# A change to a kernel

A Trainium2 kernel in raw Bass. Each change is traced through the code before it is run; then its result is given, and at the end why.

## The inputs

From the reference program:

~~~python
D_MODEL = 1024
BATCH = 1
SEQ = 512
DEPTH = 2
DEC_BATCH = 8
DEC_SEQ = 4
PAST_LEN = 2048
PAGE_SIZE = 128
N_META = 16
BLOCK = 128
META_PAD = BLOCK - N_META
CHUNK_A = 128
CHUNK_C = 64
H_A = 4
DK_A = 128
DV_A = 128
H_B = 8
DH_B = 64
H_C = 4
DK_C = 128
DV_C = 256
GATE_RANK = 16
GATE_TAU = 16.0
SB_BIAS_INIT = -6.5
D_FF = 4 * D_MODEL
N_EVEN = (DEPTH + 1) // 2
N_ODD = DEPTH // 2
MIX_EVEN = H_A * DV_A + H_B * DH_B
MIX_ODD = H_C * DV_C
EVEN_SPLITS = (H_A * DK_A, H_A * DK_A, H_A * DV_A, H_A * DV_A, H_A, H_A, H_B * DH_B, H_B * DH_B, H_B * DH_B)
ODD_SPLITS = (H_C * DK_C, H_C * DK_C, H_C * DV_C, H_C * DV_C, GATE_RANK)
EVEN_IN = sum(EVEN_SPLITS)
ODD_IN = sum(ODD_SPLITS)
EPS = 1e-6
kernel_name = "hybrid_mlstm_stickbreak_gla_decode_step"
f32 = jnp.float32
_drawn_inputs = setup_inputs
def setup_inputs(seed: int = 0) -> dict:
    key = jax.random.key(seed)
    ks = jax.random.split(key, 24)
    n_pages = PAST_LEN // PAGE_SIZE
    n_pool = (DEC_BATCH * n_pages * 5) // 4
    nrm = jax.random.normal
    page_table = jax.random.permutation(ks[8], n_pool)[:DEC_BATCH * n_pages].reshape(DEC_BATCH, n_pages).astype(jnp.int32)
    b_gate_even = jnp.concatenate([0.1 * nrm(ks[12], (N_EVEN, H_A)), 3.0 + 0.1 * nrm(ks[13], (N_EVEN, H_A))], axis=-1)
    return {
        "x_prompt": nrm(ks[0], (BATCH, SEQ, D_MODEL), f32),
        "x_sample": nrm(ks[1], (DEC_BATCH, DEC_SEQ, D_MODEL), f32),
        "cache_sb_k": nrm(ks[2], (N_EVEN, n_pool, PAGE_SIZE, H_B, DH_B), f32),
        "cache_sb_v": nrm(ks[3], (N_EVEN, n_pool, PAGE_SIZE, H_B, DH_B), f32),
        "state_mlstm_c": nrm(ks[4], (N_EVEN, DEC_BATCH, H_A, DK_A, DV_A), f32),
        "state_mlstm_n": nrm(ks[5], (N_EVEN, DEC_BATCH, H_A, DK_A), f32),
        "state_mlstm_m": nrm(ks[6], (N_EVEN, DEC_BATCH, H_A), f32),
        "state_gla_s": 0.1 * nrm(ks[7], (N_ODD, DEC_BATCH, H_C, DK_C, DV_C), f32),
        "page_table": page_table,
        "meta_tokens": nrm(ks[9], (N_META, D_MODEL), f32),
        "norm_gains": 1.0 + 0.02 * nrm(ks[10], (DEPTH, 4, D_MODEL), f32),
        "w_in_even": nrm(ks[11], (N_EVEN, D_MODEL, EVEN_IN), f32) * D_MODEL ** -0.5,
        "b_gate_even": b_gate_even,
        "b_sb_even": SB_BIAS_INIT + 0.3 * nrm(ks[23], (N_EVEN, H_B), f32),
        "g_head_even": 1.0 + 0.02 * nrm(ks[14], (N_EVEN, H_A * DV_A), f32),
        "w_out_even": nrm(ks[15], (N_EVEN, MIX_EVEN, D_MODEL), f32) * MIX_EVEN ** -0.5,
        "w_in_odd": nrm(ks[16], (N_ODD, D_MODEL, ODD_IN), f32) * D_MODEL ** -0.5,
        "w_gate_up_odd": nrm(ks[17], (N_ODD, GATE_RANK, H_C * DK_C), f32) * GATE_RANK ** -0.5,
        "b_gate_up_odd": 0.1 * nrm(ks[18], (N_ODD, H_C * DK_C), f32),
        "g_head_odd": 1.0 + 0.02 * nrm(ks[19], (N_ODD, H_C * DV_C), f32),
        "w_out_odd": nrm(ks[20], (N_ODD, MIX_ODD, D_MODEL), f32) * MIX_ODD ** -0.5,
        "w_up": nrm(ks[21], (DEPTH, D_MODEL, D_FF), f32) * D_MODEL ** -0.5,
        "w_down": nrm(ks[22], (DEPTH, D_FF, D_MODEL), f32) * D_FF ** -0.5,
    }
def setup_inputs(seed=0):
    import zlib
    import numpy as np
    out = dict(_drawn_inputs(seed))
    spreads = {}
    factors = {}
    for name, (base, spread) in spreads.items():
        noise = np.random.default_rng([zlib.crc32(name.encode()), seed]).standard_normal(out[name].shape)
        drawn = base * np.exp(spread * noise) if base else spread * noise
        out[name] = __import__('jax').numpy.asarray(drawn.astype(out[name].dtype))
    for name, factor in factors.items():
        out[name] = (out[name] * factor).astype(out[name].dtype)
    return out
~~~

## The kernel

This version passes the check below. Parts that the changes do not touch are left out, as marked.

~~~python
from contextlib import ExitStack
import numpy as np
import concourse.bass as bass
from concourse import mybir
D = 1024
P = 128
KB = D // P
SEQ, N_META, DEC_B, DEC_T = 512, 16, 8, 4
N_SAMP = DEC_B * DEC_T
N_TOK = SEQ + N_SAMP + N_META
HALF = N_TOK // 2
N_TILE = SEQ // P
SAMP0, META0 = SEQ, SEQ + N_SAMP
T4 = N_SAMP + N_META
H_A, H_B, H_C = 4, 8, 4
DH_B = 64
DV_C = 256
# ... lines 18 to 20 left out
N_EVEN_BLK = 28
QA, KA, VA, OA, QB, KBB, VB = range(0, 28, 4)
N_ODD_BLK = 24
QC, KC, VC, RC = 0, 4, 8, 16
# ... lines 25 to 31 left out
C_ID, C_ONE, C_U, C_NEG, C_NEG4, C_SBM, C_SEL, C_SEQM = 0, 128, 256, 384, 512, 560, 688, 1200
C_NEWM = 1208
C_HEAD, C_QRY = C_NEWM + 32, C_NEWM + 40
C_END = C_QRY + DEC_T
# ... lines 36 to 70 left out
class Own:
    def __init__(self, eng, sem):
        self.eng, self.sem, self.n, self.loop, self.per = eng, sem, 0, 0, 0
    def link(self, ins):
        self.n += 1
        ins.then_inc(self.sem, 1)
        self.eng.wait_ge(self.sem, self.loop + self.n)
    def start(self, i, per):
        self.loop, self.per, self.n0 = i * per, per, self.n
    def end(self, trips):
        assert self.n - self.n0 == self.per, f"steps per iteration: {self.n - self.n0}"
        self.n, self.loop = self.n0 + trips * self.per, 0
def build(nc, x, weights, w_gate, w_gdn, w_gup, k_cache, v_cache, pages, c_in, gla_in, m_in, gains, g_even, g_odd,
# ... lines 84 to 88 left out
    with ctx:
# ... lines 90 to 94 left out
        ROW = N_TOK * 4
# ... lines 96 to 113 left out
        pj = at("pj", o_pj, [P, N_EVEN_BLK, N_TOK])
# ... lines 115 to 117 left out
        cst = at("cst", o_c, [P, C_END])
        gn = at("gn", o_s, [P, 2, 4, KB])
        gev = at("gev", o_s + 256, [P, H_A])
        god = at("god", o_s + 288, [P, 8])
# ... lines 122 to 127 left out
        one, eps = one_eps[:, 0:1], one_eps[:, 1:2]
# ... lines 129 to 133 left out
        ident = cst[:, C_ID:C_ID + P]
        ones = cst[:, C_ONE:C_ONE + P]
        after = cst[:, C_U:C_U + P]
        strict = cst[:, C_SBM:C_SBM + P]
        ps = ctx.enter_context(nc.psum_tensor("ps", [P, 8, 512], f32))
# ... lines 139 to 208 left out
        own = None
# ... lines 210 to 215 left out
        S = {n: sem(n) for n in NAMES}
# ... lines 217 to 219 left out
        CREDIT = 16
# ... lines 221 to 238 left out
        COLS = [slice(0, HALF), slice(HALF, N_TOK)]
# ... lines 240 to 362 left out
                            dve.tensor_tensor(y, ps[:, 4 * h + d, 0:HALF], y, ALU.add).then_inc(S["d_dve"], 1)
# ... lines 364 to 369 left out
        def norm_act(act, n, src, split=None, after=None, first=False):
# ... lines 371 to 395 left out
        def prenorm_dve(dve, n, L, g, q):
            for h in range(2):
                dve.wait_ge(S["n_rs"], 2 * n + h + 1)
                for k in range(KB):
                    ins = dve.scalar_tensor_tensor(xn[:, k, COLS[h]], hT[:, k, COLS[h]], gn[:, L, g, k:k + 1],
# ... lines 401 to 408 left out
        def postnorm_dve(dve, n, L, g):
            for h in range(2):
                dve.wait_ge(S["n_rs"], 2 * n + h + 1)
                for k in range(KB):
                    ins = dve.scalar_tensor_tensor(xn[:, k, COLS[h]], pj[:, k, COLS[h]], gn[:, L, g, k:k + 1],
# ... lines 414 to 509 left out
        def head_dve(dve, i):
            one_ = lambda b: pj[:, bass.ds(i + b, 1), :].rearrange("p a n -> p (a n)")
# ... lines 512 to 519 left out
        def heads(eng, turn, own_steps=None):
# ... lines 521 to 527 left out
        def mlstm_dve(dve):
            def turn(i, last):
# ... lines 530 to 584 left out
                dve.scalar_tensor_tensor(pj[:, bass.ds(i, 1), SEQ:N_TOK].rearrange("p a n -> p (a n)"),
                                         ps[:, 2, 256:256 + T4], ghc[:, 0:1], so[:, SEQ:N_TOK], ALU.mult, ALU.mult)\
                   .then_inc(S["m_mix"], 1)
                dve.wait_ge(S["m_mix"], i + 2)
# ... lines 589 to 591 left out
        def mlstm_act(act):
            def turn(i, last):
# ... lines 594 to 598 left out
                act.wait_ge(S["m_mix"], i + 1)
# ... lines 600 to 602 left out
                act.activation(so[:, :], so[:, :], ACT.Ln, bias=one[:, 0:1]).then_inc(S["m_a"], 1)
                act.wait_ge(S["m_a"], i * 3 + 2)
                act.activation(so[:, :], so[:, :], ACT.Exp, scale=-1.0).then_inc(S["m_so"], 1)
                act.wait_ge(S["m_hn"], i + 1)
                for c in range(5):
                    act.activation(sT[:, 0:P], hn[:, c, :], ACT.Square, accum_out=ssq[:, c:c + 1]).then_inc(S["m_sq"], 1)
                    act.wait_ge(S["m_sq"], i * 5 + (c + 1))
                act.activation(rs5[:, :], ssq[:, :], ACT.Ln, bias=eps[:, 0:1], scale=1.0 / P).then_inc(S["m_a"], 1)
                act.wait_ge(S["m_a"], i * 3 + 3)
                act.activation(rs5[:, :], rs5[:, :], ACT.Exp, scale=-0.5).then_inc(S["m_rs"], 1)
            heads(act, turn)
        def start_pe(pe, i):
# ... lines 615 to 621 left out
            pe.transpose(ps[0:T4, 2, P:2 * P], tile(v, 4), ident).then_inc(S["m_tr"], 1)
# ... lines 623 to 633 left out
        def mlstm_pe(pe):
            q = qkv[:, 0, :]
            tile = lambda a, c: a[:, P * c:P * c + (P if c < 4 else T4)]
            def turn(i, last):
                pe.wait_ge(S["m_mix"], i + 1)
# ... lines 639 to 667 left out
                pe.transpose(ps[:, 2, 256:256 + T4], hn[0:T4, 4, :], ident[0:T4, 0:T4]).then_inc(S["m_yt"], 1)
            start_pe(pe, 0)
            heads(pe, turn)
        def new_pe(pe):
# ... lines 672 to 678 left out
            pe.matmul(ps[0:N_SAMP, 5, 0:256], after[0:N_SAMP, 0:N_SAMP], spn[:, :], start=True, stop=True).then_inc(S["d_A"], 1)
# ... lines 680 to 683 left out
        def softplus_act(act, src, dst, s, k0):
            act.activation(dst, src, ACT.Abs).then_inc(s, 1)
            act.wait_ge(s, k0 + 1)
            act.activation(dst, dst, ACT.Exp, scale=-1.0).then_inc(s, 1)
# ... lines 688 to 690 left out
        def new_act(act):
# ... lines 692 to 694 left out
            act.activation(zn[:, :], zn[:, :], ACT.Exp).then_inc(S["d_e"], 1)
        def new_dve(dve):
            own.link(dve.memset(qbd[:, :, :, :], 0.0))
            for r, c in ((0, 0), (64, 4)):
                ins = dve.tensor_copy(qbd[r:r + 64, :, :, c:c + 4],
# ... lines 700 to 702 left out
            ins.then_inc(S["d_q"], 1)
# ... lines 704 to 708 left out
            for p in range(4):
                ins = dve.scalar_tensor_tensor(v3(col(zn, p)), v3(ps[0:N_SAMP, 5, 64 * p:64 * p + 64]), DH_B ** -0.5,
                                               bsr[0:N_SAMP, 8 * p:8 * p + 8].rearrange("p (o c) -> p o c", o=1)
                                               .to_broadcast([N_SAMP, DEC_B, 8]), ALU.mult, ALU.add)
            ins.then_inc(S["d_zs"], 1)
# ... lines 714 to 718 left out
            for p in range(4):
                ins = dve.tensor_tensor(v4(col(spn, p)), v4(col(spn, p)), msk, ALU.mult)
            ins.then_inc(S["d_sp"], 1)
            dve.wait_ge(S["d_A"], 1)
            dve.tensor_tensor(zn[:, :], zn[:, :], ps[0:N_SAMP, 5, 0:256], ALU.subtract).then_inc(S["d_t"], 1)
            dve.wait_ge(S["d_e"], 1)
            for p in range(4):
                ins = dve.tensor_tensor(v4(col(zn, p)), v4(col(zn, p)), msk, ALU.mult)
            ins.then_inc(S["d_w"], 1)
# ... lines 728 to 732 left out
        def load_group(sp_, cache, buf, ready, used, i, u, g):
# ... lines 734 to 736 left out
            for a in range(PG):
# ... lines 738 to 741 left out
                sp_.dma_start(buf[g][:, a].rearrange("p b n -> p (b n)") if buf is kbuf else buf[g][:, a],
                              cache[bass.ds(page, 1), :, :].rearrange("a p n -> (a p) n")).then_inc(ready[g], 16)
# ... lines 744 to 750 left out
        def qk_pe(pe, i, u):
            pe.wait_ge(S["b_q"], i * 2 + (u + 1))
            for g in range(4):
# ... lines 754 to 758 left out
                mm.then_inc(S["k_used"], 1)
# ... lines 760 to 769 left out
        def pv_pe(pe, i, u):
            pe.wait_ge(S["b_w"], i * 2 + (u + 1))
            pe.wait_ge(S["b_ev"], i * 2 + (u + 1))
            for g in range(4):
# ... lines 774 to 777 left out
                mm.then_inc(S["v_used"], 1)
# ... lines 779 to 785 left out
        def page_z_act(act, i, u):
            act.wait_ge(S["k_used"], i * 8 + (4 * u + 8))
            act.activation(zr[:, :], ps[:, 5, :], ACT.Identity, bias=bcol[:, 0:1], scale=DH_B ** -0.5)\
               .then_inc(S["b_zr"], 1)
        def page_act(act, i, u):
            act.wait_ge(S["b_z"], i * 2 + (u + 1))
            if u:
                act.wait_ge(S["v_used"], i * 8 + 4 * u)
            softplus_act(act, ps[:, 6, :].rearrange("p (a c) -> p a c", c=ROWN), lg[:, u % 2], S["b_x"],
                         i * 4 + 2 * u).then_inc(S["b_l"], 1)
        def page_exp(act, i, u):
            act.wait_ge(S["b_t"], i * 2 + (u + 1))
            act.activation(lg[:, u % 2], lg[:, u % 2], ACT.Exp).then_inc(S["b_w"], 1)
        def page_z_dve(dve, i, u):
# ... lines 800 to 808 left out
            dve.tensor_tensor_scan(f2(ssg), f2(smk), f2(sg), 0.0, ALU.mult, ALU.add).then_inc(S["b_sp"], 1)
# ... lines 810 to 813 left out
        def own_heads_dve(dve, i, u):
            dve.wait_ge(S["v_used"], i * 8 + (4 * u + 8))
            dve.tensor_tensor(outm[:, :].rearrange("p (h d) -> p h d", d=DH_B), ps[:, 7, :]
                              .rearrange("p (h d) -> p h d", d=DH_B),
                              cst[:, C_HEAD:C_HEAD + H_B].rearrange("p (h o) -> p h o", o=1)
                              .to_broadcast([P, H_B, DH_B]), ALU.mult).then_inc(S["b_om"], 1)
        def page_out(dve, i, u):
            for r, c in ((0, 0), (64, 4)):
                ins = dve.tensor_tensor(pj[r:r + 64, QB:QB + 4, bass.ds(i * (2 * DEC_T) + (SAMP0 + DEC_T * u), DEC_T)],
# ... lines 823 to 825 left out
            ins.then_inc(S["b_ev"], 1)
# ... lines 827 to 830 left out
        def pair_dve(dve, i, u):
            blk = lambda b: pj[:, bass.ds(i + (b + u // 2), 1), :].rearrange("p a n -> p (a n)")
# ... lines 833 to 835 left out
            for j in range(2):
                r = 64 * j
                ins = dve.tensor_copy(qz[r:r + 64, j, :],
                                      pj[r:r + 64, bass.ds(i + (QB + u // 2), 1), :].rearrange("p a n -> p (a n)"))
            ins.then_inc(S["a_in"], 1)
        def values_pe(pe, i, u):
            if u:
                pe.wait_ge(S["b_ev"], i * 2 + (u + 1))
            for c in range(4):
                pe.transpose(ps[:, 4, P * c:P * c + P], vF[:, P * c:P * c + P], ident)
            pe.transpose(ps[0:N_META, 7, 384:512], vF[:, META0:N_TOK], ident).then_inc(S["v_tr"], 1)
# ... lines 847 to 862 left out
        def pz_act(act, i, u):
# ... lines 864 to 866 left out
            for dst, src in ((z[:, 0:512], ps[:, 0, :]), (z[:, 512:896], ps[:, 1, 0:384]), (z[:, 896:WZ], ps[:, 2, 0:384])):
                ins = act.activation(dst, src, ACT.Identity, scale=c, bias=bh[:, j:j + 1])
            for dst, src in ((z[0:N_META, META], ps[0:N_META, 3, :]), (z[0:N_META, METAQ], ps[0:N_META, 1, 384:400])):
                ins = act.activation(dst, src, ACT.Identity, scale=c, bias=bh[0:N_META, j:j + 1])
            ins.then_inc(S["a_x2"], 1)
# ... lines 872 to 888 left out
        def suffixes_pe(pe, i, j):
            pe.wait_ge(S["a_sp"], i * 2 + (j + 1))
            for k in range(4):
                b, c = ZB[k]
                pe.matmul(ps[:, b, c:c + WID[k]], after, sp[:, KOFF[k]:KOFF[k] + WID[k]], start=True, stop=k == 3)
                for l in range(k + 1, 4):
                    o_ = P * (l - k)
# ... lines 896 to 902 left out
        def psub_dve(dve, i, j):
            dve.wait_ge(S["a_A"], i * 2 + (j + 1))
            for dst, src in (((slice(0, P), slice(0, 512)), ps[:, 0, :]), ((slice(0, P), slice(512, 896)), ps[:, 1, 0:384]),
                             ((slice(0, P), slice(896, WZ)), ps[:, 2, 0:384]), ((slice(0, N_META), META), ps[0:N_META, 3, :]),
                             ((slice(0, N_META), METAQ), ps[0:N_META, 1, 384:400])):
                ins = dve.tensor_tensor(lz[dst], z[dst], src, ALU.subtract)
            ins.then_inc(S["a_t"], 1)
        def pexp_act(act, i, j):
            act.wait_ge(S["a_t"], i * 2 + (j + 1))
            for r, c in FULL:
                ins = act.activation(lz[r, c], lz[r, c], ACT.Exp)
            ins.then_inc(S["a_e"], 1)
# ... lines 915 to 926 left out
        def pout_dve(dve, i, j):
            dve.wait_ge(S["b_o"], i * 2 + (j + 1))
            r = slice(64 * j, 64 * j + 64)
            blk = pj[r, bass.ds(i + QB, 1), :].rearrange("p a n -> p (a n)")
            dve.tensor_scalar(blk[:, 0:SEQ], ps[r, 4, :], 1.0, None, ALU.mult)
            dve.tensor_scalar(blk[:, META0:N_TOK], ps[r, 7, 64:64 + N_META], 1.0, None, ALU.mult).then_inc(S["a_o"], 1)
        def turns(eng, step, own_steps=None):
# ... lines 934 to 942 left out
        def load_keys(sp_):
# ... lines 944 to 947 left out
            def step(i, u, last):
                for g in range(4 if not last else 0):
                    load_k(sp_, i, u + 1, g)
# ... lines 951 to 956 left out
        def attn_pe(pe):
            def step(i, u, last):
                suffixes_pe(pe, i, u)
                suffix_pe(pe, i, u)
                if not last:
                    qk_pe(pe, i, u + 1)
                    pz_pe(pe, i, u + 1)
                pv_prompt_pe(pe, i, u)
                if not last:
                    tr_pe(pe, i, u + 1)
                pv_pe(pe, i, u)
                out_pe(pe, i, u)
                if u == 1 and not last:
                    values_pe(pe, i, u + 1)
# ... lines 971 to 975 left out
        def attn_act(act):
            def step(i, u, last):
                pexp_act(act, i, u)
                page_exp(act, i, u)
                if not last:
                    page_z_act(act, i, u + 1)
                    pz_act(act, i, u + 1)
                    psoft_act(act, i, u + 1)
                    page_act(act, i, u + 1)
# ... lines 985 to 990 left out
        def attn_dve(dve):
            def step(i, u, last):
                if not last:
                    qs_dve(dve, i, u + 1)
                if u == 1 and not last:
                    pair_dve(dve, i, u + 1)
                psub_dve(dve, i, u)
                page_sub(dve, i, u)
                pmask_dve(dve, i, u)
                own_heads_dve(dve, i, u)
                pout_dve(dve, i, u)
                page_out(dve, i, u)
                if u == 1 and not last:
                    values_dve(dve, i, u + 1)
                if not last:
                    psp_dve(dve, i, u + 1)
                    page_z_dve(dve, i, u + 1)
# ... lines 1008 to 1020 left out
        X = [at("X0", o_M, [P, H_C, N_TOK]), at("X1", o_M + 4 * ROW, [P, H_C, N_TOK])]
# ... lines 1022 to 1024 left out
        AT = at("AT", o, [P, 5, H_C, P]); o += 5 * H_C * P * 4
        sfin = at("sfin", o, [P, H_C, DV_C])
        gmk = at("gmk", o, [P, 8, P], i32); o += 4096
        gm4 = at("gm4", o, [T4, 5, T4], i32); o += 960
        el = at("el", o, [P, H_C, 13]); o += 224
# ... lines 1030 to 1033 left out
        ATh = at("ATh", o, [P, 5, P]); o += 2560
        KT = at("KT", o, [P, 5, P]); o += 2560
        VT = at("VT", o, [P, 5, DV_C]); o += 5120
        Ss = at("Ss", o, [P, 5, DV_C]); o += 5120
        gqm = at("gqm", o, [P, 416]); o += 1664
        elh = at("elh", o, [P, 13]); o += 64
        gos = at("gos", o, [P, 2]); o += 32
        gsq = at("gsq", o, [P, 5]); o += 32
        grs = at("grs", o, [P, 5]); o += 32
        assert o <= o_M + 16 * ROW
        o = o_pj
        gq = at("gq", o, [P, N_TOK]); o += ROW
        gk = at("gk", o, [P, N_TOK]); o += ROW
        gv = at("gv", o, [P, 2, N_TOK]); o += 2 * ROW
        sr = at("sr", o, [P, 2, N_TOK]); o += 2 * ROW
        gkm = at("gkm", o, [N_SAMP, DEC_B, P]); o += 4096
        assert o <= o_pj + 8 * ROW
        on = at("on", o_pj + 24 * ROW, [P, 5, DV_C])
# ... lines 1052 to 1055 left out
        s0b = at("s0b", o_xn, [P, 2, DEC_B, DV_C])
# ... lines 1057 to 1071 left out
        def lgate_pe(pe):
            for h in range(H_C):
                pe.matmul(ps[:, 3, T4 * h:T4 * h + T4], wgu[:, P * h:P * h + P], gd[:, SEQ:N_TOK], start=True, stop=True)
            for h in range(H_C):
# ... lines 1076 to 1078 left out
        def lgate_act(act):
            act.wait_ge(S["g_lg"], 1)
            for h in range(H_C):
                ins = act.activation(lgn[:, h, SEQ:N_TOK], ps[:, 3, T4 * h:T4 * h + T4], ACT.Identity, scale=-1.0,
                                     bias=bgu[:, h:h + 1])
            ins.then_inc(S["g_nb"], 1)
            for h in range(H_C):
                ins = act.activation(lgn[:, h, 0:SEQ], ps[:, 4 + h, :], ACT.Identity, scale=-1.0, bias=bgu[:, h:h + 1])
            ins.then_inc(S["g_a"], 1)
# ... lines 1088 to 1090 left out
        def softgate_dve(dve):
            dve.wait_ge(S["g_l"], 1)
            dve.scalar_tensor_tensor(flat(lgp[:, :, :]), flat(lgn[:, :, :]), 0.0, flat(lgp[:, :, :]), ALU.max, ALU.add)\
               .then_inc(S["g_sp"], 1)
        def gla_pre_act(act):
            for l, w in enumerate(LEVELS[:-1]):
                act.wait_ge(S["g_ex"], l + 1)
                e = E[:, :, 0:SEQ] if w > 8 else E[:, :, :]
                act.activation(e, e, ACT.Exp, scale=1.0 / TAU).then_inc(S["g_E"], 1)
            act.wait_ge(S["g_x"], 7)
            act.activation(E[:, :, :], cum[:, :, :], ACT.Exp, scale=-1.0 / TAU).then_inc(S["g_E"], 1)
            act.wait_ge(S["g_ex"], 8)
            act.activation(E[:, :, :], E[:, :, :], ACT.Exp, scale=1.0 / TAU).then_inc(S["g_E"], 1)
            for a, b, c in ((0, 4, cum[:, :, P - 1:SEQ:P]), (4, 12, cum[:, :, SAMP0 + DEC_T - 1:META0:DEC_T]),
                            (12, 13, cum[:, :, N_TOK - 1:N_TOK])):
                act.activation(el[:, :, a:b], c, ACT.Exp, scale=-1.0 / TAU).then_inc(S["g_el"], 1)
        def level_exp_dve(dve, l):
            w = LEVELS[l]
            if w > 8:
# ... lines 1110 to 1112 left out
                shape = [P, H_C, SEQ // (2 * w), w]
            else:
# ... lines 1115 to 1117 left out
                shape = [P, H_C * N_TOK // (2 * w), w]
            if l:
                dve.wait_ge(S["g_x"], l)
            r = sl(cum[:, :, :], ref).to_broadcast(shape)
            dve.tensor_tensor(sl(E[:, :, :], lo), sl(cum[:, :, :], lo), r, ALU.subtract)
            dve.tensor_tensor(sl(E[:, :, :], hi), r, sl(cum[:, :, :], hi), ALU.subtract).then_inc(S["g_ex"], 1)
            def scale():
                x = X[l % 2]
                q, k = pj[:, QC:QC + 4, :], pj[:, KC:KC + 4, :]
# ... lines 1127 to 1131 left out
            return scale
        def level_pick(dve, l):
            if l:
                dve.wait_ge(S["g_c"], UNITS.index((l, 0)))
            for c in range(5):
# ... lines 1137 to 1140 left out
                if c < 4:
                    dve.copy_predicated(AT[:, c, :, :], gmk[:, l:l + 1, :].to_broadcast([P, H_C, P]),
                                        ps[:, u % 8, :].rearrange("p (h n) -> p h n", n=P)).then_inc(S["g_c"], 1)
                else:
                    dve.copy_predicated(AT[0:T4, 4, :, 0:T4], gm4[:, l - 3:l - 2, :].to_broadcast([T4, H_C, T4]),
                                        ps[0:T4, u % 8, 0:H_C * T4].rearrange("p (h n) -> p h n", n=T4)).then_inc(S["g_c"], 1)
        def levels_pe(pe):
            for u, (l, c) in enumerate(UNITS):
# ... lines 1149 to 1154 left out
                for h in range(H_C):
                    k, q = (X[l % 2][:, h, cols],) * 2 if l < 7 else (pj[:, KC + h, cols], pj[:, QC + h, cols])
                    mm = pe.matmul(ps[0:n, u % 8, h * n:h * n + n], k, q, start=True, stop=True)
                mm.then_inc(S["g_p"], 1)
        def gla_pre_dve(dve):
# ... lines 1160 to 1162 left out
            for h in range(H_C):
                own.link(dve.tensor_tensor_scan(cum[:, h, :], rst[:, :], lgp[:, h, :], 0.0, ALU.mult, ALU.add))
            own.link(dve.memset(AT[:, :, :, :], 0.0))
            dve.tensor_scalar(pj[:, QC:QC + 4, :], pj[:, QC:QC + 4, :], float(P) ** -0.5, None, ALU.mult)
            for l in range(7):
                scale = level_exp_dve(dve, l)
                if l:
                    level_pick(dve, l - 1)
                scale()
            level_pick(dve, 6)
            dve.wait_ge(S["g_E"], 8)
            level_pick(dve, 7)
            own.link(dve.tensor_tensor(X[0][:, :, :], pj[:, QC:QC + 4, :], E[:, :, :], ALU.mult))
            ch = lambda a: a[:, :, 0:SEQ].rearrange("p h (c t) -> p h c t", t=P)
            sm = lambda a: a[:, :, SAMP0:META0].rearrange("p h (s t) -> p h s t", t=DEC_T)
            dve.tensor_tensor(ch(E), ch(cum), ch(cum)[:, :, :, P - 1:P].to_broadcast([P, H_C, 4, P]), ALU.subtract)
            dve.tensor_tensor(sm(E), sm(cum), sm(cum)[:, :, :, DEC_T - 1:DEC_T].to_broadcast([P, H_C, DEC_B, DEC_T]), ALU.subtract)
            dve.tensor_tensor(E[:, :, META0:N_TOK], cum[:, :, META0:N_TOK],
                              cum[:, :, N_TOK - 1:N_TOK].to_broadcast([P, H_C, N_META]), ALU.subtract).then_inc(S["g_ex"], 1)
            dve.wait_ge(S["g_E"], 9)
            own.link(dve.tensor_tensor(X[1][:, :, :], pj[:, KC:KC + 4, :], E[:, :, :], ALU.mult))
            dve.wait_ge(S["g_el"], 3)
# ... lines 1185 to 1309 stand in the diff
        @block.sync
        def _(sp_):
            for half in range(2):
                sp_.dma_start(hT[:, 4 * half:4 * half + 4, :], x[:, 4 * half:4 * half + 4, :]).then_inc(S["xld"], 16)
            for dst, src in ((cst[:, :], const), (gn[:, :, :, :], gains), (gev[:, :], g_even), (god[:, :], g_odd),
                             (bgu[:, :], b_gup), (bsb[:, :], b_sb), (bsr[:, :], b_sbrow), (bcol[:, :], b_sbcol), (bg[:, :], b_gate),
                             (ptab[:, :], pages), (mst[:, :], m_in), (wg[:, :, :], w_gate)):
                sp_.dma_start(dst, src).then_inc(S["cld"], 16)
            load_pairs(sp_, 0, SLAB0["out0"] + 2)
            sp_.wait_ge(S["cld"], 16 * N_CONST)
            sp_.wait_ge(S["pj_done"], 4 * S_EVEN + CREDIT)
            load_keys(sp_)
            sp_.wait_ge(S["b_ev"], 9)
# ... lines 1323 to 1325 left out
        def _(pool):
# ... lines 1327 to 1329 left out
            pool.wait_ge(S["pj_done"], 4 * S_EVEN + CREDIT)
            pool.dma_start(c0[:, :, :, :], c_in).then_inc(S["c0ld"], 16)
            pool.wait_ge(S["pj_act"], 2 * S_EVEN + CREDIT)
            pool.wait_ge(S["pj_dve"], 2 * S_EVEN + CREDIT)
            for b in range(2):
                pool.dma_start(kv_out[:, 4 * b:4 * b + 4, :], pj[:, KBB + 4 * b:KBB + 4 * b + 4, :]).then_inc(S["out"], 16)
# ... lines 1336 to 1348 left out
            pool.wait_ge(S["pj_done"], 4 * (PJ0["odd"] + S_ODD) + CREDIT)
# ... lines 1350 to 1352 left out
            for j in range(2):
                pool.dma_start(s0b[:, j, :, :], gla_in[j]).then_inc(SLD[j], 16)
            for h in range(H_C):
                pool.wait_ge(S["h_s0"], h + 1)
                pool.dma_start(s_sample[h], s0b[:, h % 2, :, :]).then_inc(S["sst"], 16)
                pool.wait_ge(S["sst"], 16 * h + 16)
                if h + 2 < H_C:
                    pool.dma_start(s0b[:, h % 2, :, :], gla_in[h + 2]).then_inc(SLD[h % 2], 16)
            pool.dma_start(s_prompt.rearrange("h p n -> p h n"), sfin[:, :, :]).then_inc(S["sst"], 16)
            pool.wait_ge(S["sst"], 16 * (H_C + 1))
            pool.sem_inc(S["sfree"], 1)
            for h in range(2):
                pool.wait_ge(S["n_h"], 7 + h)
                pool.dma_start(y_out[:, :, COLS[h]], hT[:, :, COLS[h]]).then_inc(S["out"], 16)
# ... lines 1367 to 1373 stand in the diff
            norm_pe(pe, 0)
            gates_pe(pe)
            pe.wait_ge(S["n_lo"], 2)
            proj_pe(pe, "even")
            rows_pe(pe)
            mlstm_pe(pe)
            new_pe(pe)
            attn_pe(pe)
            pe.wait_ge(S["n_lo"], 4)
            proj_pe(pe, "out0")
            norm_pe(pe, 1)
            norm_pe(pe, 2)
            pe.wait_ge(S["n_lo"], 6)
# ... lines 1387 to 1404 left out
        def _(act):
# ... lines 1406 to 1414 left out
            act.wait_ge(S["b_ev"], 9)
            split_mix_act(act, 1, ((0, 0), (QB, 4)))
            proj_act(act, "out0")
            pj_all(act, "out0")
            norm_act(act, 1, pj[:, 0:8, :])
            norm_act(act, 2, hT, split=1, after=0)
            mlp_act(act, 0)
            act.wait_ge(S["d_dve"], 128 + CREDIT)
            norm_act(act, 3, pj[:, 0:8, :])
            norm_act(act, 4, hT, split=2, after=2)
            gdown_act(act)
            lgate_act(act)
            proj_act(act, "odd", beside=softgate_act)
# ... lines 1428 to 1434 stand in the diff
            pj_all(act, "out1")
            norm_act(act, 5, pj[:, 0:8, :])
            norm_act(act, 6, hT, split=3, after=4)
            mlp_act(act, 1)
            act.wait_ge(S["d_dve"], 256 + CREDIT)
            norm_act(act, 7, pj[:, 0:8, :])
        @block.vector
        def _(dve):
            nonlocal own
            own = Own(dve, S["dve"])
            dve.memset(one[:, :], 1.0)
            dve.memset(eps[:, :], EPS)
# ... lines 1447 to 1467 left out
            split_mix_dve(dve, 4, ((VC, 0), (VC + 4, 4)))
# ... lines 1469 to 1476 left out
_OUTS = [(P, KB, N_TOK), (P, 8, N_TOK), (P, H_A, P + 1), (P, H_A, DEC_B, P + 1), (H_A, 1), (H_A, DEC_B),
         (H_C, P, DV_C), (H_C, P, DEC_B, DV_C)]
def lay_out(i):
# ... lines 1480 to 1491 left out
    tok = np.concatenate([i["x_prompt"][0], i["x_sample"].reshape(N_SAMP, D), i["meta_tokens"]])
# ... lines 1493 to 1499 left out
    return {
# ... lines 1501 to 1517 left out
        "b_sbrow": np_(np.broadcast_to(np.repeat(i["b_sb_even"][0], DEC_T), (P, 32))),
        "b_sbcol": np_(np.tile(np.repeat(i["b_sb_even"][0], DEC_T), 4)[:, None]),
# ... lines 1520 to 1522 left out
        "masks4": level_masks(T4, (np.arange(T4) < N_SAMP).astype(int), (8, 4, 2, 1, 0)),
    }
def kernel(**inputs):
# ... lines 1526 to 1541 left out
    prompt = lambda a: np.concatenate([a[META0:], a[:SEQ]]).reshape(1, 1, N_META + SEQ, H_B, DH_B)
    samp = lambda a: a[SAMP0:META0].reshape(1, DEC_B, DEC_T, H_B, DH_B)
    cp, cs = cp.transpose(1, 0, 2), cs.transpose(2, 1, 0, 3)
    out = (y[:SEQ].reshape(1, SEQ, D), y[SAMP0:META0].reshape(DEC_B, DEC_T, D), prompt(k), prompt(v),
# ... lines 1546 to 1548 left out
~~~

## The check

Each version is built for the chip and then run in the instruction-level simulator with its race detector on. The run must end, and the outputs must be finite and agree with the reference within bounds. A version can fail by a data race, a semaphore race, a deadlock, NaN or inf, wrong values, a read of memory that it has not written, or a refusal by the build. The simulator fills memory that was never written with NaN and refuses most reads of bytes that still belong to an earlier tile. The race detector takes semaphore waits and drains, with what follows from them, as order. Queue order serves between TensorE's matmuls and transposes, except in the row-tile case below; on another engine it does not order a compute instruction's write after an earlier compute instruction's read, whatever the distance. It also counts as data races, when nothing orders them, two engines on one PSUM bank and 32-partition quadrant, reads included; two matmuls from different row tiles of one tiling mode into one bank and quadrant; and two Pool instructions in which different Q7 cores both read or both write the same 16 partitions, the cores being counted from each operand's start partition. A wait on an engine's compute instruction covers its earlier compute instructions. Most reads of SBUF or PSUM bytes last written under another tensor's name are refused, padding included.

## Change 1, to the kernel above

~~~diff
--- before.py
+++ after.py
@@ -1185,125 +1185,149 @@
             own.link(dve.memset(gqm[:, :], 0.0))
             own.link(dve.memset(gsq[:, :], 1.0))
             dve.memset(on[:, :, :], 0.0)
+        def gla_turns(eng, step, own_steps=None):
+            with eng.Fori(0, H_C // 2 - 1) as i:
+                if own_steps:
+                    own.start(i, own_steps)
+                for u in range(2):
+                    step(i, u, False)
+                if own_steps:
+                    own.end(H_C // 2 - 1)
+            for u in range(2):
+                step(H_C // 2 - 1, u, u == 1)
+        one_ = lambda a: a.rearrange("p a n -> p (a n)")
+        def gla_head_dve(dve, i, u):
+            hd = bass.ds(i * 2 + u, 1)
+            dve.tensor_scalar(gq[:, :], one_(X[0][:, hd, :]), 1.0, None, ALU.mult)
+            dve.tensor_copy(gk[:, :], one_(X[1][:, hd, :]))
+            dve.tensor_copy(ATh[:, :, :], AT[:, :, hd, :].rearrange("p c h n -> p c (h n)"))
+            dve.tensor_copy(gv[:, :, :], pj[:, bass.ds(i * 4 + (VC + 2 * u), 2), :])
+            own.link(dve.tensor_copy(elh[:, :], one_(el[:, hd, :])))
+            dve.tensor_copy(gqm[:, :].rearrange("p (s c) -> p s c", c=52)[:, :, 0:4],
+                            gq[:, SAMP0:META0].rearrange("p (s t) -> p s t", t=DEC_T)).then_inc(S["h_cp"], 1)
+        def gla_evac_dve(dve, i, u):
+            dve.wait_ge(S["h_tr"], i * 2 + (u + 1))
+            dve.tensor_scalar(KT[:, 0:4, :], ps[:, 0, :].rearrange("p (c n) -> p c n", n=P), 1.0, None, ALU.mult)
+            own.link(dve.tensor_copy(KT[0:T4, 4, :], ps[0:T4, 1, 0:P]))
+            dve.tensor_copy(VT[:, 0:2, :], ps[:, 2, :].rearrange("p (c n) -> p c n", n=DV_C))
+            dve.tensor_copy(VT[:, 2:4, :], ps[:, 3, :].rearrange("p (c n) -> p c n", n=DV_C))
+            dve.tensor_copy(VT[0:T4, 4, :], ps[0:T4, 1, P:P + DV_C])
+            dve.tensor_tensor(gkm[:, :, :], KT[0:N_SAMP, 4:5, :].to_broadcast([N_SAMP, DEC_B, P]),
+                              cst[0:N_SAMP, C_SEQM:C_SEQM + DEC_B].rearrange("p (s o) -> p s o", o=1)
+                              .to_broadcast([N_SAMP, DEC_B, P]), ALU.mult).then_inc(S["h_kv"], 1)
         def gla_dve(dve):
-            with dve.Fori(0, H_C // 2) as i:
-                own.start(i, 20)
-                for j in range(2):
-                    n = i * 2 + (j + 1)
-                    hd = i * 2 + j
-                    one_ = lambda a: a.rearrange("p a n -> p (a n)")
-                    dve.tensor_scalar(gq[:, :], one_(X[0][:, bass.ds(hd, 1), :]), 1.0, None, ALU.mult)
-                    dve.tensor_copy(gk[:, :], one_(X[1][:, bass.ds(hd, 1), :]))
-                    dve.tensor_copy(ATh[:, :, :], AT[:, :, bass.ds(hd, 1), :].rearrange("p c h n -> p c (h n)"))
-                    dve.tensor_copy(gv[:, :, :], pj[:, bass.ds(i * 4 + (VC + 2 * j), 2), :])
-                    dve.tensor_copy(elh[:, :], one_(el[:, bass.ds(hd, 1), :]))
-                    own.link(dve.tensor_copy(gos[:, :], god[:, bass.ds(i * 4 + 2 * j, 2)]))
-                    dve.tensor_copy(gqm[:, :].rearrange("p (s c) -> p s c", c=52)[:, :, 0:4],
-                                    gq[:, SAMP0:META0].rearrange("p (s t) -> p s t", t=DEC_T)).then_inc(S["h_cp"], 1)
-                    dve.wait_ge(S["h_tr"], n)
-                    dve.tensor_copy(KT[:, 0:4, :], ps[:, 0, :].rearrange("p (c n) -> p c n", n=P))
-                    own.link(dve.tensor_copy(KT[0:T4, 4, :], ps[0:T4, 1, 0:P]))
-                    dve.tensor_copy(VT[:, 0:2, :], ps[:, 2, :].rearrange("p (c n) -> p c n", n=DV_C))
-                    dve.tensor_copy(VT[:, 2:4, :], ps[:, 3, :].rearrange("p (c n) -> p c n", n=DV_C))
-                    dve.tensor_copy(VT[0:T4, 4, :], ps[0:T4, 1, P:P + DV_C])
-                    dve.tensor_tensor(gkm[:, :, :], KT[0:N_SAMP, 4:5, :].to_broadcast([N_SAMP, DEC_B, P]),
-                                      cst[0:N_SAMP, C_SEQM:C_SEQM + DEC_B].rearrange("p (s o) -> p s o", o=1)
-                                      .to_broadcast([N_SAMP, DEC_B, P]), ALU.mult).then_inc(S["h_kv"], 1)
-                    dve.wait_ge(S["h_kvs"], n)
-                    own.link(dve.tensor_copy(Ss[:, 0, :], ps[:, 4, 0:DV_C]))
-                    for c in range(4):
-                        b, o_ = divmod(c + 1, 2)
-                        own.link(dve.scalar_tensor_tensor(Ss[:, c + 1, :], Ss[:, c, :], elh[:, c:c + 1],
-                                                          ps[:, 4 + b, o_ * DV_C:(o_ + 1) * DV_C], ALU.mult, ALU.add))
-                    dve.tensor_copy(sfin[:, bass.ds(hd, 1), :], Ss[:, 4:5, :]).then_inc(S["h_S"], 1)
-                    dve.wait_ge(S["h_t4"], n)
-                    for s in range(DEC_B):
-                        b, o_ = SKV[s]
-                        ins = dve.scalar_tensor_tensor(s0b[:, j, s, :], s0b[:, j, s, :], elh[:, 4 + s:5 + s],
-                                                       ps[:, b, o_:o_ + DV_C], ALU.mult, ALU.add)
-                    ins.then_inc(S["h_s0"], 1)
-                    dve.wait_ge(S["h_rs"], n)
-                    for c in range(4):
-                        ins = dve.tensor_scalar(on[:, c, :], ps[:, 4 + c // 2, (c % 2) * DV_C:(c % 2 + 1) * DV_C],
-                                                grs[:, c:c + 1], None, ALU.mult)
-                    dve.tensor_scalar(on[0:T4, 4, :], ps[0:T4, 1, 0:DV_C], grs[0:T4, 4:5], None, ALU.mult)\
-                       .then_inc(S["h_y"], 1)
-                    dve.wait_ge(S["h_sg"], n)
-                    own.link(dve.tensor_tensor(sr[:, :, :], sr[:, :, :], pj[:, bass.ds(i * 4 + (RC + 2 * j), 2), :], ALU.mult))
-                    dve.wait_ge(S["h_yt"], n)
-                    for b in range(2):
-                        blk = one_(pj[:, bass.ds(i * 4 + (VC + 2 * j + b), 1), :])
-                        own.link(dve.scalar_tensor_tensor(blk[:, 0:SEQ], ps[:, 6 + b, :], gos[:, b:b + 1], sr[:, b, 0:SEQ],
-                                                 ALU.mult, ALU.mult))
-                        ins = dve.scalar_tensor_tensor(blk[:, SEQ:N_TOK], ps[:, 0, T4 * b:T4 * b + T4], gos[:, b:b + 1],
-                                                       sr[:, b, SEQ:N_TOK], ALU.mult, ALU.mult)
-                    ins.then_inc(S["h_mix"], 1)
-                    dve.wait_ge(S["h_mix"], n)
-                own.end(H_C // 2)
+            def step(i, u, last):
+                n = i * 2 + (u + 1)
+                hd = i * 2 + u
+                dve.wait_ge(S["h_kvs"], n)
+                own.link(dve.tensor_copy(Ss[:, 0, :], ps[:, 4, 0:DV_C]))
+                for c in range(4):
+                    b, o_ = divmod(c + 1, 2)
+                    own.link(dve.scalar_tensor_tensor(Ss[:, c + 1, :], Ss[:, c, :], elh[:, c:c + 1],
+                                                      ps[:, 4 + b, o_ * DV_C:(o_ + 1) * DV_C], ALU.mult, ALU.add))
+                dve.tensor_copy(sfin[:, bass.ds(hd, 1), :], Ss[:, 4:5, :]).then_inc(S["h_S"], 1)
+                dve.wait_ge(S["h_t4"], n)
+                for s in range(DEC_B):
+                    b, o_ = SKV[s]
+                    ins = dve.scalar_tensor_tensor(s0b[:, u, s, :], s0b[:, u, s, :], elh[:, 4 + s:5 + s],
+                                                   ps[:, b, o_:o_ + DV_C], ALU.mult, ALU.add)
+                ins.then_inc(S["h_s0"], 1)
+                dve.wait_ge(S["h_s0"], n)
+                dve.wait_ge(S["h_rs"], n)
+                for c in range(4):
+                    dve.tensor_scalar(on[:, c, :], ps[:, 4 + c // 2, (c % 2) * DV_C:(c % 2 + 1) * DV_C],
+                                      grs[:, c:c + 1], None, ALU.mult)
+                dve.tensor_scalar(on[0:T4, 4, :], ps[0:T4, 1, 0:DV_C], grs[0:T4, 4:5], None, ALU.mult)\
+                   .then_inc(S["h_y"], 1)
+                if not last:
+                    gla_head_dve(dve, i, u + 1)
+                dve.tensor_copy(gos[:, :], god[:, bass.ds(i * 4 + 2 * u, 2)])
+                dve.wait_ge(S["h_sg"], n)
+                own.link(dve.tensor_tensor(sr[:, :, :], sr[:, :, :], pj[:, bass.ds(i * 4 + (RC + 2 * u), 2), :], ALU.mult))
+                dve.wait_ge(S["h_yt"], n)
+                for b in range(2):
+                    blk = one_(pj[:, bass.ds(i * 4 + (VC + 2 * u + b), 1), :])
+                    own.link(dve.scalar_tensor_tensor(blk[:, 0:SEQ], ps[:, 6 + b, :], gos[:, b:b + 1], sr[:, b, 0:SEQ],
+                                                      ALU.mult, ALU.mult))
+                    ins = dve.scalar_tensor_tensor(blk[:, SEQ:N_TOK], ps[:, 4, T4 * b:T4 * b + T4], gos[:, b:b + 1],
+                                                   sr[:, b, SEQ:N_TOK], ALU.mult, ALU.mult)
+                ins.then_inc(S["h_mix"], 1)
+                dve.wait_ge(S["h_mix"], n + 1)
+                if not last:
+                    gla_evac_dve(dve, i, u + 1)
+            gla_head_dve(dve, 0, 0)
+            gla_evac_dve(dve, 0, 0)
+            gla_turns(dve, step, 20)
         SKV = [(6, 256), (7, 0), (7, 256), (0, 0), (0, 256), (2, 0), (2, 256), (3, 0)]
         def gla_act(act):
-            with act.Fori(0, H_C // 2) as i:
-                for j in range(2):
-                    n = i * 2 + (j + 1)
-                    act.wait_ge(S["h_cp"], n)
-                    rr = pj[:, bass.ds(i * 4 + (RC + 2 * j), 2), :]
-                    act.activation(sr[:, :, :], rr, ACT.Exp, scale=-1.0).then_inc(S["h_a"], 1)
-                    act.wait_ge(S["h_a"], i * 4 + (2 * j + 1))
-                    act.activation(sr[:, :, :], sr[:, :, :], ACT.Ln, bias=one[:, 0:1]).then_inc(S["h_a"], 1)
-                    act.wait_ge(S["h_a"], i * 4 + (2 * j + 2))
-                    act.activation(sr[:, :, :], sr[:, :, :], ACT.Exp, scale=-1.0).then_inc(S["h_sg"], 1)
-                    act.wait_ge(S["h_o"], n)
-                    for c in range(5):
-                        src = ps[:, 4 + c // 2, (c % 2) * DV_C:(c % 2 + 1) * DV_C] if c < 4 else ps[0:T4, 1, 0:DV_C]
-                        m = P if c < 4 else T4
-                        act.activation(on[0:m, c, :], src, ACT.Square, accum_out=gsq[0:m, c:c + 1]).then_inc(S["h_q"], 1)
-                    act.wait_ge(S["h_q"], i * 10 + (5 * j + 5))
-                    act.activation(grs[:, :], gsq[:, :], ACT.Ln, bias=eps[:, 0:1], scale=1.0 / DV_C).then_inc(S["h_b"], 1)
-                    act.wait_ge(S["h_b"], n)
-                    act.activation(grs[:, :], grs[:, :], ACT.Exp, scale=-0.5).then_inc(S["h_rs"], 1)
+            def step(i, u, last):
+                n = i * 2 + (u + 1)
+                act.wait_ge(S["h_cp"], n)
+                act.wait_ge(S["h_mix"], n)
+                rr = pj[:, bass.ds(i * 4 + (RC + 2 * u), 2), :]
+                act.activation(sr[:, :, :], rr, ACT.Exp, scale=-1.0).then_inc(S["h_a"], 1)
+                act.wait_ge(S["h_a"], i * 4 + (2 * u + 1))
+                act.activation(sr[:, :, :], sr[:, :, :], ACT.Ln, bias=one[:, 0:1]).then_inc(S["h_a"], 1)
+                act.wait_ge(S["h_a"], i * 4 + (2 * u + 2))
+                act.activation(sr[:, :, :], sr[:, :, :], ACT.Exp, scale=-1.0).then_inc(S["h_sg"], 1)
+                act.wait_ge(S["h_o"], n)
+                for c in range(5):
+                    src = ps[:, 4 + c // 2, (c % 2) * DV_C:(c % 2 + 1) * DV_C] if c < 4 else ps[0:T4, 1, 0:DV_C]
+                    m = P if c < 4 else T4
+                    act.activation(on[0:m, c, :], src, ACT.Square, accum_out=gsq[0:m, c:c + 1]).then_inc(S["h_q"], 1)
+                act.wait_ge(S["h_q"], i * 10 + (5 * u + 5))
+                act.activation(grs[:, :], gsq[:, :], ACT.Ln, bias=eps[:, 0:1], scale=1.0 / DV_C).then_inc(S["h_b"], 1)
+                act.wait_ge(S["h_b"], n)
+                act.activation(grs[:, :], grs[:, :], ACT.Exp, scale=-0.5).then_inc(S["h_rs"], 1)
+            gla_turns(act, step)
+        def gla_start_pe(pe, i, u):
+            tile = lambda a, c: a[:, P * c:P * c + (P if c < 4 else T4)]
+            pe.wait_ge(S["h_cp"], i * 2 + (u + 1))
+            pe.wait_ge(SLD[u % 2], i * 16 + 16 * (u // 2 + 1))
+            for c in range(4):
+                pe.transpose(ps[:, 0, c * P:(c + 1) * P], tile(gk, c), ident)
+                for b in range(2):
+                    pe.transpose(ps[:, 2 + c // 2, (c % 2) * DV_C + b * P:(c % 2) * DV_C + (b + 1) * P],
+                                 tile(gv[:, b], c), ident)
+            pe.transpose(ps[0:T4, 1, 0:P], tile(gk, 4), ident)
+            for b in range(2):
+                mm = pe.transpose(ps[0:T4, 1, P + b * P:2 * P + b * P], tile(gv[:, b], 4), ident)
+            mm.then_inc(S["h_tr"], 1)
         def gla_pe(pe):
-            with pe.Fori(0, H_C // 2) as i:
-                for j in range(2):
-                    n = i * 2 + (j + 1)
-                    tile = lambda a, c: a[:, P * c:P * c + (P if c < 4 else T4)]
-                    pe.wait_ge(S["h_cp"], n)
-                    pe.wait_ge(SLD[j], i * 16 + 16)
+            tile = lambda a, c: a[:, P * c:P * c + P]
+            def step(i, u, last):
+                n = i * 2 + (u + 1)
+                pe.wait_ge(S["h_kv"], n)
+                pe.matmul(ps[:, 4, 0:DV_C], KT[N_SAMP:T4, 4, :], VT[N_SAMP:T4, 4, :], start=True, stop=True)
+                for c in range(4):
+                    b, o_ = divmod(c + 1, 2)
+                    mm = pe.matmul(ps[:, 4 + b, o_ * DV_C:(o_ + 1) * DV_C], KT[:, c, :], VT[:, c, :], start=True, stop=True)
+                for s in range(DEC_B):
+                    b, o_ = SKV[s]
+                    mm = pe.matmul(ps[:, b, o_:o_ + DV_C], gkm[:, s, :], VT[0:N_SAMP, 4, :], start=True, stop=True)
+                mm.then_inc(S["h_kvs"], 1)
+                pe.matmul(ps[0:T4, 1, 0:DV_C], ATh[0:T4, 4, 0:T4], VT[0:T4, 4, :], start=True, stop=False)
+                for s in range(DEC_B):
+                    mm = pe.matmul(ps[0:T4, 1, 0:DV_C], gqm[:, T4 * s:T4 * s + T4], s0b[:, u, s, :], start=False,
+                                   stop=s == DEC_B - 1)
+                mm.then_inc(S["h_t4"], 1)
+                pe.wait_ge(S["h_S"], n)
+                for c in range(4):
+                    out = ps[:, 4 + c // 2, (c % 2) * DV_C:(c % 2 + 1) * DV_C]
+                    pe.matmul(out, ATh[:, c, :], VT[:, c, :], start=True, stop=False)
+                    mm = pe.matmul(out, tile(gq, c), Ss[:, c, :], start=False, stop=True)
+                mm.then_inc(S["h_o"], 1)
+                pe.wait_ge(S["h_y"], n)
+                for b in range(2):
                     for c in range(4):
-                        pe.transpose(ps[:, 0, c * P:(c + 1) * P], tile(gk, c), ident)
-                        for b in range(2):
-                            pe.transpose(ps[:, 2 + c // 2, (c % 2) * DV_C + b * P:(c % 2) * DV_C + (b + 1) * P],
-                                         tile(gv[:, b], c), ident)
-                    pe.transpose(ps[0:T4, 1, 0:P], tile(gk, 4), ident)
-                    for b in range(2):
-                        mm = pe.transpose(ps[0:T4, 1, P + b * P:2 * P + b * P], tile(gv[:, b], 4), ident)
-                    mm.then_inc(S["h_tr"], 1)
-                    pe.wait_ge(S["h_kv"], n)
-                    for s in range(DEC_B):
-                        b, o_ = SKV[s]
-                        pe.matmul(ps[:, b, o_:o_ + DV_C], gkm[:, s, :], VT[0:N_SAMP, 4, :], start=True, stop=True)
-                    pe.matmul(ps[:, 4, 0:DV_C], KT[N_SAMP:T4, 4, :], VT[N_SAMP:T4, 4, :], start=True, stop=True)
-                    for c in range(4):
-                        b, o_ = divmod(c + 1, 2)
-                        mm = pe.matmul(ps[:, 4 + b, o_ * DV_C:(o_ + 1) * DV_C], KT[:, c, :], VT[:, c, :], start=True, stop=True)
-                    mm.then_inc(S["h_kvs"], 1)
-                    pe.matmul(ps[0:T4, 1, 0:DV_C], ATh[0:T4, 4, 0:T4], VT[0:T4, 4, :], start=True, stop=False)
-                    for s in range(DEC_B):
-                        mm = pe.matmul(ps[0:T4, 1, 0:DV_C], gqm[:, T4 * s:T4 * s + T4], s0b[:, j, s, :], start=False,
-                                       stop=s == DEC_B - 1)
-                    mm.then_inc(S["h_t4"], 1)
-                    pe.wait_ge(S["h_S"], n)
-                    for c in range(4):
-                        out = ps[:, 4 + c // 2, (c % 2) * DV_C:(c % 2 + 1) * DV_C]
-                        pe.matmul(out, ATh[:, c, :], VT[:, c, :], start=True, stop=False)
-                        mm = pe.matmul(out, tile(gq, c), Ss[:, c, :], start=False, stop=True)
-                    mm.then_inc(S["h_o"], 1)
-                    pe.wait_ge(S["h_y"], n)
-                    for b in range(2):
-                        for c in range(4):
-                            pe.transpose(ps[:, 6 + b, c * P:(c + 1) * P], on[:, c, b * P:(b + 1) * P], ident)
-                    for b in range(2):
-                        mm = pe.transpose(ps[:, 0, T4 * b:T4 * b + T4], on[0:T4, 4, b * P:(b + 1) * P], ident[0:T4, 0:T4])
-                    mm.then_inc(S["h_yt"], 1)
+                        pe.transpose(ps[:, 6 + b, c * P:(c + 1) * P], on[:, c, b * P:(b + 1) * P], ident)
+                for b in range(2):
+                    mm = pe.transpose(ps[:, 4, T4 * b:T4 * b + T4], on[0:T4, 4, b * P:(b + 1) * P], ident[0:T4, 0:T4])
+                mm.then_inc(S["h_yt"], 1)
+                if not last:
+                    gla_start_pe(pe, i, u + 1)
+            gla_start_pe(pe, 0, 0)
+            gla_turns(pe, step)
         SLD = [sem("sld0"), sem("sld1")]
         N_CONST, N_OUT = 12, 4
         block = ctx.enter_context(nc.Block())
@@ -1367,7 +1391,7 @@
         @block.tensor
         def _(pe):
             for name, n in (("lo", 2), ("pj_done", CREDIT), ("pj_act", CREDIT), ("pj_dve", CREDIT), ("dn_done", CREDIT),
-                            ("d_dve", CREDIT), ("u_lo", 2), ("k_used", 4), ("v_used", 4), ("b_ev", 1), ("m_mix", 1),
+                            ("d_dve", CREDIT), ("u_lo", 2), ("k_used", 4), ("v_used", 4), ("b_ev", 1), ("m_mix", 1), ("h_mix", 1),
                             ("a_o", 1)):
                 pe.sem_inc(S[name], n)
             pe.wait_ge(S["cld"], 16 * N_CONST)
@@ -1428,7 +1452,7 @@
             pj_all(act, "odd")
             gla_pre_act(act)
             gla_act(act)
-            act.wait_ge(S["h_mix"], 4)
+            act.wait_ge(S["h_mix"], H_C + 1)
             act.wait_ge(S["sfree"], 1)
             split_mix_act(act, 4, ((VC, 0), (VC + 4, 4)))
             proj_act(act, "out1")
~~~

### Trace

1. The diff, in order.
   - `gla_turns`: `Fori(0, 1)` around two steps, then two straight steps with i = 1; `last` only on the fourth.
   - `gla_head_dve` and `gla_evac_dve`: the old head and evacuation copies split out. They touch gq, gk, ATh, gv, elh, gqm / KT, VT, gkm, banks 0 to 3, and h_cp, h_tr, h_kv.
   - `gla_dve`: the next head's copies come after h_y; the gos copy moves; a new h_s0 wait is added; tail tokens are read from bank 4 instead of 0; h_mix is waited at n + 1.
   - `gla_act`: a new wait h_mix >= n.
   - `gla_start_pe`: the next head's transposes come after h_yt. `gla_pe`: SKV matmuls go after the state matmuls; tail transposes go to bank 4.
   - h_mix starts at 1; Act's last wait is 5.

2. Trip and step counts. Links in one non-last step: Ss[0] 1, the Ss loop 4, elh 1, sr 1, the b loop 2, KT 1, which makes 10. Two steps give 20, equal to `own_steps`. The prologue's two links precede `own.start`, so n0 already holds them. `own.end(1)` sets n = n0 + 20, which is what one trip did. The straight steps then count on with loop = 0. The last step has fewer links, but no assertion covers it. The counts agree.

3. Indices with u + 1 = 2. From (i=0, u=1): hd = 2, gv reads pj VC+4..5, the h_tr wait is 3, the h_cp wait is 3. From (1, 0): hd = 3, gv at 4 + VC + 2 = VC+6, waits of 4. SLD: (0,0) gives SLD[0] >= 16; (0,1) gives SLD[1] >= 16; (0,2) gives SLD[0] >= 0 + 16·2 = 32; (1,1) gives SLD[1] >= 32. Pool issues the reload of s0b[:, 0] after h_s0 >= 1 and its store, so 32 is the reload of head 2. gos reads god at 0, 2, 4, 6 of 8. Everything is in range.

4. h_mix. PE adds 1 at the start, DVE adds one a head. Act waits 1, 2, 3, 4 for heads 1 to 4, which is "the previous head is mixed". DVE waits 2..5 and Act's end waits 5. Can a DVE increment meet Act's wait for 1 before PE's? DVE's first increment needs h_yt, from PE after its `sem_inc`, so the order is fixed. A waiter on h_mix in left-out lines cannot be checked.

5. Does the early head copy overwrite something still read? It follows h_rs(n), which follows h_o(n).
   - gq and ATh: their last PE reads are the h_o matmuls and, before them, the h_t4 matmul.
   - gk and gv: read by transposes ending in h_tr(n), waited in the evacuation.
   - gqm: read before h_t4(n).
   - elh: read by DVE in the Ss chain (linked) and in the eight s0b updates. Queue order does not cover this write after read; the added `dve.wait_ge(S["h_s0"], n)` does.
   - gq was also read by DVE's own gqm copy, whose h_cp leads through PE to the waited h_tr.
   Each buffer has a wait between.

6. Inside the head: the elh link covers the gq write before the gqm copy reads gq. The gv source, VC+2(u+1), is disjoint from the blocks VC+2u, VC+2u+1 written later in the step. Those output blocks were read by the earlier gv copy, behind h_cp and h_tr. The first call overwrites gq, gk and gv over pj blocks 0 to 3; their earlier readers, the two X products, carry links.

7. The gos copy lost its own link. Its readers come after `own.link` on the sr product, a later DVE instruction, whose wait covers it. The previous step's gos readers end at h_mix, waited at n + 1. This is closed on both sides.

8. sr and grs on ScalarE. After h_cp(2), now early, would Act's Exp overwrite sr while DVE still multiplies by it for head 1? Act also waits h_mix >= 2, attached to the last product, which covers the earlier ones. The same wait orders the grs rewrite after DVE's reads. gsq is rewritten after h_b. `on` is rewritten by Square only after h_o(n+1), which PE reaches after its h_yt transposes of `on`.

9. Banks, first half of a step. After h_kv PE writes bank 4 (0:512), bank 5, bank 6 (0:256), then SKV in 6, 7, 0, 2, 3. DVE's evacuation reads of 0 to 3 precede h_kv. h_kvs now sits on the last SKV matmul, so DVE reads 4, 5, 6 with all these done. Meanwhile PE writes bank 1 only. After h_S PE writes 4 and 5; DVE, after h_t4, reads 6, 7, 0, 2, 3. Act, after h_o, reads 4, 5, 1; DVE may still be in 6, 7, 0, 2, 3. No bank is shared.

10. Banks, second half. DVE reads 4, 5, 1 after h_rs, when Act is done. After h_y PE transposes into 6, 7 and 4, whose readers came before h_y. PE then goes straight on to `gla_start_pe`, writing 0, 2, 3, 1, while DVE reads 6, 7 and 4. Had the tail stayed in bank 0 these would clash; it is in bank 4 at columns 0 to 95, and DVE reads exactly `T4 * b` there. PE returns to bank 4 only after h_kv(n+1), behind the h_mix wait. They remain disjoint.

11. Row tiles. The META matmul uses rows 32 to 47 into bank 4; SKV matmuls use rows 0 to 31 and never bank 4. Bank 6 takes c = 3 with all 128 rows, then SKV at column 256 with 32 rows: a different tiling mode. The on[0:T4] transposes in bank 4 are separated from the next META matmul by h_yt, DVE and h_kv. Accumulation: `start=True` clears bits for a whole bank on the 32-partition quadrants it writes, as the Trainium skill's PSUM page says, but the reordered matmuls are single ones. The open groups are one at a time per bank: bank 1 alone, and in 4 and 5 each start/stop pair finishes before the next starts.

12. Evacuation targets. KT and VT were last read by h_o matmuls, gkm by SKV before h_kvs, and KT by DVE's gkm product before h_kv. Ss is rewritten after h_kvs(n+1), behind h_o(n), and the sfin copy's h_S was taken by PE before. s0b: PE reads it after SLD, DVE updates after h_t4, Pool stores after h_s0. Pool reads sfin after h_s0 = 4.

13. Cycle check. DVE step n needs h_rs and h_sg of n; Act's n needs h_mix of the previous head and h_cp(n), given in the previous step before that h_mix. PE's start n+1 needs h_cp(n+1), issued before DVE waits h_yt(n), and the SLD reload, which needs only h_s0 of head n - 1. No cycle arises, and the last step starts nothing unmatched.

14. Legality. `tensor_scalar` from bank 0 into KT has one PSUM input; shapes [P,4,P] agree. `own`, `SKV` and `SLD` are bound before the calls run. The riskiest new access is the elh overwrite after the s0b updates, closed by the h_s0 wait; next is the DVE tail read beside PE's early transposes, closed by bank 4. Nothing found fails, so the forecast is a pass, with a small remainder for left-out waiters on h_mix.

Verdict before the run: it passes the check (chance of passing: 91 in 100).

### Result

The version passed the check.

## Why change 1 passed

A near version failed with a data race:

~~~text
RaceCondition: Single-core race (core 0)
WRITE(elh_148) without proper synchronization with prior op READ(elh_148) which is DVE instruction #1078, but this WRITE is only synchronized with DVE instructions through #1077.
Prior Instruction I-7924 : DVE TensorScalarPtr wait:S[h_t4]>=1 out=[dt.float32@s0b_162_set:[[4096, 128], [1, 256]]] in=[dt.float32@s0b_162_set:[[4096, 128], [1, 256]], dt.float32@elh_148_set+4:[[13, 128], [1, 1]], dt.float32@ps_set+3328:[[4096, 128], [1, 256]]] op0=AluOpType.mult reverse0=False op1=AluOpType.add reverse1=False apply_transpose=False is_tensor_scalar_addr=False is_scalar_tensor_tensor=True is_tensor_tensor_scan=False negate_second_output=False 
[cut]
~~~

From that version to this one:

~~~diff
--- before.py
+++ after.py
@@ -1233,4 +1233,5 @@
                                                    ps[:, b, o_:o_ + DV_C], ALU.mult, ALU.add)
                 ins.then_inc(S["h_s0"], 1)
+                dve.wait_ge(S["h_s0"], n)
                 dve.wait_ge(S["h_rs"], n)
                 for c in range(4):
~~~

The weak place is the hoisted `gla_head_dve(dve, i, u + 1)`, which overwrites `elh` while the current head's decode-state updates may still be reading it as `elh[:, 4 + s:5 + s]`. Before the change, `dve.wait_ge(S["h_mix"], n)` at the end of a head ordered those reads before the next overwrite. The hoisted copy comes before that wait.

`dve.wait_ge(S["h_rs"], n)` does not replace it. `h_rs` follows `h_o`, which follows `h_S`, and `h_S` is raised on the `sfin` copy issued before the eight updates.

The near version's message fits. The unprotected read has `wait:S[h_t4]>=1`, `elh_148_set+4`, and `ps_set+3328`. Since 3328 = 6·512 + 256, this is `SKV[0]`, the update with s = 0. It is DVE #1078, and the write is ordered only through #1077, likely the `sfin` copy. The message is cut before it names the write, which is likely the next head's `elh` copy.

The added `dve.wait_ge(S["h_s0"], n)` waits on the increment of the eighth update, and a wait on an engine's compute instruction covers its earlier compute instructions. The deciding rule comes from the check as stated: DVE queue order does not order a write after an earlier read. The pass does not establish chip behaviour.

The trace in hindsight. The forecast was right. Step 5 decided it, naming the eight `elh` reads and the added `h_s0` wait.

False:
- Step 6, "their earlier readers, the two X products": of the two, only the `X[0]` product reads blocks 0 to 3. `X[1]` reads `KC` blocks 4 to 7, and PE's level-7 matmuls also read `pj[:, QC + h, cols]`.
- Step 12, "KT and VT were last read by h_o matmuls": those read `VT` but not `KT`. PE last reads `KT` in the state matmuls before `h_kvs`.
- Step 13, the reload "needs only h_s0 of head n - 1": Pool also waits for that head's store through `sst`.

None changes the outcome. Step 4's doubt about left-out `h_mix` waiters is settled for the simulator by the pass.

To carry over. When a next-iteration copy on DVE is hoisted above the old end-of-iteration wait, find the last DVE read of each overwritten buffer and check that a wait the copy still follows covers that read, not merely an earlier instruction.
